# A change to a kernel

A Trainium2 kernel in Tile. Each change is traced through the code before it is run; then its result is given, and at the end why.

## The inputs

From the reference program:

~~~python
D_MODEL = 1024
BATCH = 1
SEQ = 256
DEPTH = 2
N_META = 16
CHUNK = 128
PAD = CHUNK - N_META
EPS = 1e-6
NEG_INF = -1e30
D_FF = 2816
FOX_HEADS = 8
FOX_DIM = 64
FOX_W = FOX_HEADS * FOX_DIM
GDN_HEADS = 4
GDN_DK = 128
GDN_DV = 128
GDN_CONV = 4
GDN_QKW = GDN_HEADS * GDN_DK
GDN_VW = GDN_HEADS * GDN_DV
GDN_QKV = 2 * GDN_QKW + GDN_VW
HYB_SIZES = (FOX_W, FOX_W, FOX_W, FOX_HEADS, GDN_QKV, GDN_HEADS, GDN_HEADS, GDN_VW)
HYB_IN = 3 * FOX_W + FOX_HEADS + GDN_QKV + 2 * GDN_HEADS + GDN_VW
MIX_W = FOX_W + GDN_VW
RWKV_HEAD = 64
RWKV_HEADS = D_MODEL // RWKV_HEAD
RWKV_DECAY_LORA = 64
RWKV_A_LORA = 64
RWKV_GATE_LORA = 160
RWKV_GN_EPS = 64e-5
_first_inputs = first_inputs
_narrow_inputs = first_inputs
ATTN_HEADS = 8
HEAD_DIM = 64
ATTN_W = ATTN_HEADS * 2 * HEAD_DIM
Q_BLOCK = 128
LRU_W = D_MODEL
LRU_BLOCKS = 8
LRU_BW = LRU_W // LRU_BLOCKS
LRU_C = 8.0
CONV_W = 4
N_BRANCH = 2
IN_COLS = 3 * ATTN_W + 2 * LRU_W + N_BRANCH * D_MODEL
PEER_HEADS = 8
N_KEYS = 128
def setup_inputs(seed=0):
    out = dict(first_inputs(seed))
    for name, value in second_inputs(seed + 1).items():
        if name != "x":
            out[name + "_2"] = value
    return out
def setup_inputs(seed=0):
    import zlib
    import numpy as np
    out = dict(_drawn_inputs(seed))
    spreads = {}
    factors = {'lambda_qk_2': 3.553,
     'subln_g_2': 29.877,
     'conv_b_2': 6.587,
     'gate_a_b_2': 23.674,
     'gate_x_b_2': 22.879}
    for name, (base, spread) in spreads.items():
        noise = np.random.default_rng([zlib.crc32(name.encode()), seed]).standard_normal(out[name].shape)
        drawn = base * np.exp(spread * noise) if base else spread * noise
        out[name] = __import__('jax').numpy.asarray(drawn.astype(out[name].dtype))
    for name, factor in factors.items():
        out[name] = (out[name] * factor).astype(out[name].dtype)
    return out
~~~

## The kernel

This version passes the check below. Parts that the changes do not touch are left out, as marked.

~~~python
import math
from contextlib import ExitStack, contextmanager
import numpy as np
import concourse.bass as bass
import concourse.tile as tile
from concourse import mybir
# ... lines 7 to 12 stand in the diff
AF = mybir.ActivationFunctionType
OP = mybir.AluOpType
AX = mybir.AxisListType
PSUM = bass.MemoryType.PSUM
P = 128
KT = 8
T1 = 272
NM = 16
# ... lines 21 to 28 left out
class Core:
    def __init__(self, tc, ctx, a):
# ... lines 31 to 33 left out
        self.wp = ctx.enter_context(tc.tile_pool(name="wp", bufs=2))
        self.xp = ctx.enter_context(tc.tile_pool(name="xp", bufs=2))
        self.tp = ctx.enter_context(tc.tile_pool(name="tp", bufs=3))
        self.ps = ctx.enter_context(tc.tile_pool(name="ps", bufs=4, space=PSUM))
        self.n, self.active, self.due, self.ahead = 0, [], [], []
# ... lines 39 to 47 left out
    def pmm(self, shape=(P, 512), tag="mm", bufs=3):
        return self.ps.tile(list(shape), F32, name=self.nm(tag), tag=tag, bufs=bufs)
    def wload(self, src, n, rows=P):
        nc = self.nc
        if self.ahead:
            return self.ahead.pop()
        w = self.wp.tile([P, n], F32, name=self.nm("w"), tag="w", bufs=WB)
        nc.sync.dma_start(w[:rows], src)
        hi, lo = [], []
        for s in range(0, n, 512):
            e = min(n, s + 512)
            wh = self.wp.tile([P, e - s], F32R, name=self.nm("wh"), tag="wh", bufs=4)[:rows]
            wl = self.wp.tile([P, e - s], F32R, name=self.nm("wl"), tag="wl", bufs=4)[:rows]
            self.at_s = nc.scalar.copy(wh, w[:rows, s:e])
            self.at_v = nc.vector.tensor_tensor(wl, w[:rows, s:e], wh, op=OP.subtract)
            hi.append(wh)
            lo.append(wl)
        return Halves(hi), Halves(lo)
# ... lines 66 to 78 left out
    def mm3(self, out, wh, wl, xh, xl, start, stop):
        mm = self.nc.tensor.matmul
        mm(out, wh, xh, start=start, stop=False)
        mm(out, wh, xl, start=False, stop=False)
        self.at_t = mm(out, wl, xh, start=False, stop=stop)
    def split(self, src, T, tag, bufs=2):
# ... lines 85 to 90 left out
    def rstd(self, h, T, n, eps, defer=lambda i, f: f()):
# ... lines 92 to 100 left out
        N = len(tiles)
# ... lines 102 to 112 left out
        def rows():
# ... lines 114 to 123 left out
        V = self.nc.vector
        i = r.bitcast(I32)
        V.tensor_scalar(i, m.bitcast(I32), 1, None, op0=OP.logical_shift_right)
        V.tensor_scalar(i, i, -1, 0x5F3759DF, op0=OP.mult, op1=OP.add)
        for _ in range(3):
# ... lines 129 to 131 left out
    def prep(self, h, g, T, eps=1e-6):
# ... lines 133 to 142 left out
    def cols(self, src, name, n=KT):
# ... lines 144 to 146 left out
    def ffn(self, h, g, w_in, w_out, T, lo=0):
        with ExitStack() as ctx:
            self._ffn(ctx, h, g, w_in, w_out, T, lo)
    def _ffn(self, ctx, h, g, w_in, w_out, T, lo):
# ... lines 151 to 153 left out
        N = T - lo
# ... lines 155 to 171 left out
        for j in range(22):
            ps = []
            for s in range(2):
                self.tick()
                wh, wl = self.wload(w_in[j, s], KT * P)
# ... lines 177 to 183 left out
        for m in range(KT):
            p = self.pmm()
            for q0, q1 in ((0, 8), (8, 15), (15, 22)):
                wh, wl = self.wload(w_out[m, :, q0 * P : q1 * P], (q1 - q0) * P)
# ... lines 188 to 192 left out
    K, M = w.shape
# ... lines 194 to 197 left out
    T, D = x.shape
# ... lines 199 to 253 left out
class Block1(Core):
# ... lines 255 to 278 left out
        nc.scalar.activation(e, e, AF.Exp, scale=-1.0)
# ... lines 280 to 291 left out
        nc, a, T = self.nc, self.a, T1
        with ExitStack() as ctx:
            self._hybrid(ctx, h, g)
    def _hybrid(self, ctx, h, g):
        nc, a, T = self.nc, self.a, T1
        hp = ctx.enter_context(self.tc.tile_pool(name=self.nm("hy"), bufs=1))
        V, S, G, M, TR = nc.vector, nc.scalar, nc.gpsimd, nc.tensor.matmul, nc.tensor.transpose
        nm, after, tick = self.nm, self.after, self.tick
        def ht(shape, name, dt=F32, tag=None, bufs=1):
            return hp.tile(list(shape), dt, name=nm(name), tag=tag or name, bufs=bufs)
        psm = lambda: self.pmm(tag="sm", bufs=4)
        ident, ones = self.ident, self.ones
        xh, xl, r = self.prep(h, g, T)
        mask = self.konst(hp, "mask", U8, 12)
# ... lines 306 to 320 left out
        og = self.cols_in(hp, a["hyb_o_gain"], 1)
        V.tensor_scalar(og, og, 0.5, None, op0=OP.mult)
# ... lines 323 to 327 left out
        def proj(j):
            tick()
            wh, wl = self.wload(a["hyb_w"][j], KT * P)
# ... lines 331 to 336 left out
        cols, lg = ht([P, 3, 12], "cols"), ht([P, 3, 12], "lg")
# ... lines 338 to 515 left out
        def gate(hd):
            p = proj(12 + hd)
            z = ht([P, T], "cy", bufs=2)
            V.tensor_tensor(z, p, r, op=OP.mult)
            th = ht([P, T], "cth", bufs=2)
            S.activation(th, z, AF.Tanh, scale=0.5)
            V.scalar_tensor_tensor(gz[:, hd], th, 1.0, z, op0=OP.add, op1=OP.mult)
# ... lines 523 to 534 left out
        oh, ol = [ht([P, 4, T], "ofh", F32R, tag="rawq")], [ht([P, 4, T], "ofl", F32R, tag="rawk")]
        def chunk(i):
            n = TILES[i][1]
            LT, N = lt[i], Ns[i]
            Tt, X = ht([P, 4, n], f"ivt{i}"), ht([P, 4, n], f"ivx{i}")
            yield from self.inverse(LT[:n], N[:n], Tt[:n], X[:n], mask, n, 4, int(math.log2(n)), psm)
        o_g = ht([P, 4, T], "og", tag="rawv")
        def recur():
            st = None
            for i, (t0, n) in enumerate(TILES):
# ... lines 545 to 577 left out
                if i < 2:
                    st = s2
# ... lines 580 to 605 left out
        def attend(j, i):
# ... lines 607 to 609 left out
            L = ht([P, 2, T], "L", bufs=3)
# ... lines 611 to 669 left out
        for m in range(KT):
            wh, wl = self.wload(a["hyb_w_out"][m], KT * P)
# ... lines 672 to 680 left out
    def inverse(self, LT, N, Tt, X, mask, n, H, levels, psm):
        nc = self.nc
        V, S, M = nc.vector, nc.scalar, nc.tensor.matmul
        ident = self.ident[:n, :n]
        v3 = lambda p: p[:n, : H * n].rearrange("p (a b) -> p a b", a=H)
        mk = lambda b, t=0: mask[:n, (7 * t + b) * P : (7 * t + b) * P + n].unsqueeze(1).to_broadcast([n, H, n])
        def flip(dst, src):
            p = psm()
            for q in range(H):
                nc.tensor.transpose(p[:n, q * n : (q + 1) * n], src[:, q], ident)
            S.copy(dst, v3(p))
        S.copy(N, ident.unsqueeze(1).to_broadcast([n, H, n]))
        V.copy_predicated(N, mk(0), LT)
        yield
        flip(Tt, N)
        yield
        for b in range(1, levels):
            p = psm()
            for q in range(H):
                M(p[:n, q * n : (q + 1) * n], LT[:, q], Tt[:, q], start=True, stop=True)
            S.copy(X, v3(p))
            yield
            p = psm()
            last = b == levels - 1
            for q in range(H):
                M(p[:n, q * n : (q + 1) * n], *((X[:, q], N[:, q]) if last else (N[:, q], X[:, q])), start=True, stop=True)
            if last:
                V.copy_predicated(N, mk(b), v3(p))
            else:
                V.copy_predicated(Tt, mk(b, 1), v3(p))
                yield
                flip(N, Tt)
                yield
    def base(self, LT, N, Tt, L, id64, mask, H):
        V, S = self.nc.vector, self.nc.scalar
# ... lines 716 to 741 stand in the diff
    def together(self, tasks, width, until=None, aside=None, once=False):
        active = self.active
        while tasks or active:
            while tasks and len(active) < width:
                active.append(tasks.pop(0))
            for t in list(active):
                if next(t, self) is self:
                    active.remove(t)
            if aside is not None and next(aside, self) is self:
                aside = None
            if once or until is not None and until not in active and until not in tasks:
                break
        for _ in aside or ():
            pass
    def weave(self, *parts):
        parts = [[g, n, 0] for g, n in zip(parts[::2], parts[1::2])]
        while parts:
            t = min(parts, key=lambda t: (t[2] + 0.5) / t[1])
            t[2] += 1
            if next(t[0], self) is self:
# ... lines 762 to 765 left out
    def _rwkv(self, ctx, h, g):
        nc, a, T = self.nc, self.a, T1
        V, S, G, M, TR = nc.vector, nc.scalar, nc.gpsimd, nc.tensor.matmul, nc.tensor.transpose
        nm = self.nm
        psm = lambda: self.pmm(tag="sm", bufs=4)
        op_ = ctx.enter_context(self.tc.tile_pool(name=nm("ro"), bufs=1))
        def mk(pool):
            def f(shape, name, dt=F32, tag=None, bufs=1):
                return pool.tile(list(shape), dt, name=nm(name), tag=tag or name, bufs=bufs)
            return f
        ot = mk(op_)
        NT = 256
# ... lines 778 to 790 left out
        BK = [ot([P, 4, P], f"BK{m}") for m in range(8)]
        AR = [ot([P, 4, P], f"AR{m}") for m in range(8)]
# ... lines 793 to 811 left out
        def project(name, m, x, n0):
            wh, wl = self.wload(a[name][m], KT * P)
# ... lines 814 to 817 left out
        with ExitStack() as c1:
# ... lines 819 to 845 left out
            def lora(name, n, x, lo=0):
                wh, wl = self.wload(a[name], KT * n)
# ... lines 848 to 964 left out
        with ExitStack() as c2_:
            p2 = c2_.enter_context(self.tc.tile_pool(name=nm("r2"), bufs=1))
            t2 = mk(p2)
            mask = self.konst(p2, "mask64", U8)
            gm = self.konst(p2, "gm")
            id64 = t2([P, 64], "id64")
            V.tensor_tensor(id64, ident[:, :64], ident[:, 64:], op=OP.add)
            halves = lambda t: t.rearrange("p (q r y) -> p r q y", r=2, y=64)
            four = lambda p: p[:, :256].rearrange("p (a b) -> p a b", a=4)
            def values():
                for m in range(KT):
                    wh, wl = self.wload(a["rwkv_w_v"][m], KT * P)
                    yield
                    p = self.pmm()
                    for k in range(KT):
                        self.mm3(p[:, :T], wh[:, k * P : (k + 1) * P], wl[:, k * P : (k + 1) * P], xv[0][k], xv[1][k], k == 0, k == KT - 1)
                        if k == 3:
                            yield
                    S.copy(vf[m], p[:, :T])
                    yield
            LK = t2([P, 16, 16], "LK0")[32:48]
            N0 = t2([P, 4, 64], "N0")
            def first():
                p = psm()
                for m in range(KT):
                    bcast(p[:, m * NM : (m + 1) * NM], rh[:, :NM], rl[:, :NM], m)
                x = c0[:, :, 0:3:2]
                V.tensor_tensor(x, x, p[:, :P].rearrange("p (m y) -> p m y", m=8).unsqueeze(2).to_broadcast([P, 8, 2, NM]), op=OP.mult)
                yield
                LT, Tt, X = (t2([P, 4, 64], f"{t}f") for t in ("LT", "Tt", "X"))
                for r_ in range(2):
                    b0 = 64 * r_
                    pl, pt, pk = psm(), psm(), psm()
                    V.memset(pl[:, :P], 0.0)
                    V.memset(pt[:, :P], 0.0)
                    for e in range(8):
                        q, j = 32 * (e % 4), e // 4
                        s = slice(j * 64 + q % 64, j * 64 + q % 64 + 16)
                        b_, k_, a_ = (c0[b0 : b0 + 64, e, x] for x in range(3))
                        M(pl[q : q + 16, s], b_, a_, start=True, stop=True)
                        M(pt[q : q + 16, s], a_, b_, start=True, stop=True)
                        M(pk[32:48, e * 16 : (e + 1) * 16], k_, a_, start=True, stop=True)
                    two = lambda t: t[:, 2 * r_ : 2 * r_ + 2].rearrange("p a b -> p (a b)")
                    S.copy(two(LT), pl[:, :P])
                    self.base(LT[:, 2 * r_ : 2 * r_ + 2], N0[:, 2 * r_ : 2 * r_ + 2], Tt[:, 2 * r_ : 2 * r_ + 2], pt[:, :P].rearrange("p (a b) -> p a b", a=2), id64, mask, 2)
                    V.tensor_tensor(LK[:, 8 * r_ : 8 * r_ + 8], pk[32:48, :128].rearrange("p (a b) -> p a b", a=8), gm[32:48, 32:48].unsqueeze(1).to_broadcast([16, 8, 16]), op=OP.mult)
                    yield
# ... lines 1012 to 1017 stand in the diff
                        p = psm()
                        bcast(p[:, :T], rh, rl, m)
                        for t in (AR, BK):
                            x = inner(t[m])
                            V.tensor_tensor(x, x, c4(p[:, NM:T]), op=OP.mult)
                        if m % 2:
                            yield
                z = turn[0] = (turn[0] + 1) % 2
                LT, Tt, X = (t2([P, 8, 64], f"{t}{z}") for t in ("LT", "Tt", "X"))
                N, gt = t2([P, 8, 64], "N", bufs=3), []
                for c in range(2):
                    ch = 2 * (i - 1) + c
                    ps = [psm() for _ in range(2)]
                    for q in range(4):
                        for r_ in range(2):
                            hs = slice(64 * r_, 64 * r_ + 64)
                            M(ps[r_][:, q * P : (q + 1) * P], BK[4 * g + q][hs, ch], AR[4 * g + q][hs, ch], start=True, stop=True)
                    x = t2([P, 8, P], f"G{c}", bufs=3)
                    for r_ in range(2):
                        V.tensor_tensor(x[:, 4 * r_ : 4 * r_ + 4], ps[r_].rearrange("p (a b) -> p a b", a=4), gm[:, (1 - c) * P : (2 - c) * P].unsqueeze(1).to_broadcast([P, 4, P]), op=OP.mult)
# ... lines 1038 to 1055 stand in the diff
            def start(g):
                UV, bk = t2([P, 512], f"UV0{g}"), t2([P, 4, P], f"bt{g}")
                U0, V0 = UV[:16], UV[32:48]
                G.memset(UV[:32], 0.0)
                G.memset(bk[:32], 0.0)
                p, p_ = psm(), psm()
                for q in range(4):
                    m, sl = 4 * g + q, slice(q * P, (q + 1) * P)
                    M(p[32:48, sl], vf[m][:, :NM], ident, start=True, stop=True)
# ... lines 1065 to 1067 left out
                for s in (slice(0, 16), slice(32, 48)):
                    V.tensor_copy(bk[s].rearrange("p a b -> p (a b)"), p_[s])
                yield
                Z0 = t2([P, 2, 64], f"Z0{g}")
# ... lines 1072 to 1078 left out
                ps = [psm() for _ in range(2)]
# ... lines 1080 to 1086 left out
                st = t2([P, 4, 64], "st", bufs=4)
                p = psm()
                for q in range(4):
                    for r_ in range(2):
                        M(p[64 * r_ : 64 * r_ + 64, q * 64 : (q + 1) * 64], bk[:48, q, 64 * r_ : 64 * r_ + 64], UV[:48, vc(q, r_)], start=True, stop=True)
                V.tensor_tensor(st, four(p), pc[:, 0, 4 * g : 4 * g + 4].unsqueeze(2).to_broadcast([P, 4, 64]), op=OP.mult)
                yield
                return st
            def chunks(g):
                st = yield from start(g)
                for i in (1, 2):
                    while (g, i) not in solved:
                        yield
                    N, gt = solved[g, i]
                    t0 = TILES[i][0]
                    UV = [t2([P, 8, 64], f"UV{c}{g}") for c in range(2)]
                    p = psm()
                    for q in range(4):
                        TR(p[:, q * P : (q + 1) * P], vf[4 * g + q][:, t0 : t0 + P], ident)
                    for c, cp in enumerate((S.copy, V.tensor_copy)):
# ... lines 1107 to 1117 stand in the diff
                        ch = 2 * (i - 1) + c
                        us, vs = us_[c], vs_[c]
                        ps = [psm() for _ in range(2)]
# ... lines 1121 to 1130 stand in the diff
                            for q in range(4):
                                TR(p[:, q * P : (q + 1) * P], BK[4 * g + q][:, ch], ident)
# ... lines 1133 to 1141 stand in the diff
                            p = psm()
                            for q in range(4):
                                for r_ in range(2):
                                    hs = slice(64 * r_, 64 * r_ + 64)
                                    M(p[hs, q * 64 : (q + 1) * 64], bt[:, q, hs], UV[c][:, 4 * r_ + q], start=True, stop=True)
                            s2 = t2([P, 4, 64], "st", bufs=4)
                            V.tensor_tensor(s2, four(p), st, op=OP.add)
                            V.tensor_tensor(s2, s2, pc[:, 1 + ch, 4 * g : 4 * g + 4].unsqueeze(2).to_broadcast([P, 4, 64]), op=OP.mult)
                            yield
                        ps = [psm() for _ in range(2)]
                        for r_ in range(2):
                            for q in range(4):
                                M(ps[r_][vs, q * 64 : (q + 1) * 64], gt[c][:, 4 * r_ + q, vs], UV[c][:, 4 * r_ + q], start=q == 0, stop=False, skip_group_check=True)
                        for q in range(4):
                            for r_ in range(2):
                                hs = slice(64 * r_, 64 * r_ + 64)
                                M(ps[r_][vs, q * 64 : (q + 1) * 64], AR[4 * g + q][hs, ch, vs], st[hs, q], start=False, stop=q == 3, skip_group_check=True)
                        for r_ in range(2):
                            (V.tensor_copy if r_ else S.copy)(halves(Y[vs])[:, r_], four(ps[r_][vs]))
                        if ch < 3:
                            st = s2
                        yield
                    freed[0] += 1
                    after.append(finish(g, i))
            oh, ol, gg = {}, {}, []
            def finish(g, i):
                sl, Y = slice((i - 1) * P, i * P), Ys[g, i]
                st, mv = t2([P, 8, 6], "gst", bufs=2), t2([P, 8, 2], "gmv", bufs=4)
                Y3 = Y.rearrange("p (a b) -> p a b", a=8)
                for s in range(8):
                    V.bn_stats(st[:, s], Y3[:, s])
                for s in range(8):
                    V.bn_aggr(mv[:, s], st[:, s])
                mean, rs = mv[:, :, 0], mv[:, :, 1]
                V.tensor_scalar(rs, rs, 64e-5, None, op0=OP.add)
                G.tensor_tensor(rs, rs, self.mhalf[:, :1].to_broadcast([P, 8]), op=OP.pow)
                V.tensor_tensor(Y3, Y3, mean.unsqueeze(2).to_broadcast([P, 8, 64]), op=OP.subtract)
# ... lines 1179 to 1182 left out
                vs = [vf[4 * g + q][:, NM:][:, sl] for q in range(4)]
                for q in range(4):
                    V.tensor_tensor(vs[q], vs[q], p[:, q * P : (q + 1) * P], op=OP.mult)
                V.tensor_tensor(Y3, Y3, rs.unsqueeze(2).to_broadcast([P, 8, 64]), op=OP.mult)
                yield
                p = psm()
                for q in range(4):
                    TR(p[:, q * P : (q + 1) * P], Y[:, q * P : (q + 1) * P], ident)
# ... lines 1191 to 1199 stand in the diff
                    V.scalar_tensor_tensor(t, t, col(LB, m), gg[m][:, sl], op0=OP.add, op1=OP.mult)
                    S.copy(oh[m][:, sl], t)
# ... lines 1202 to 1208 stand in the diff
                for m in range(8):
                    ms = slice(m * P, (m + 1) * P)
                    p = self.pmm()
                    self.mm3(p[:, :NT], g2[0][0][:, ms], g2[0][1][:, ms], gh[:, 0], gl[:, 0], True, False)
                    self.mm3(p[:, :NT], g2[1][0][:, ms], g2[1][1][:, ms], gh[:32, 1], gl[:32, 1], False, True)
                    t = self.xp.tile([P, T], F32, name=nm("gg"), tag=f"xh{m}", bufs=1)[:, :NT]
# ... lines 1215 to 1248 stand in the diff
    q = w_in
    small = np.concatenate([q[:, 1536:1544], q[:, 3080:3088]], 1)
    big = np.concatenate([q[:, 1544:3080], q[:, 3088:3600], q[:, 0:1536]], 1)
    return {
        "hyb_small": small.reshape(8, P, 16).transpose(1, 0, 2).reshape(P, 128),
        "hyb_w": blocks(big),
# ... lines 1255 to 1261 left out
def lay_rwkv(mu, w_r, w_k, w_v, w0, w1, w2, a0, a1, a2, g1, g2, k_k, k_a, r_k, ln_w, ln_b, w_o):
    vec = np.concatenate([colsof(v.reshape(-1)) for v in (a0, k_k, k_a, r_k, ln_w, ln_b)] + [colsof(mu[i]) for i in range(6)], 1)
    return {
# ... lines 1265 to 1273 left out
        "rwkv_w_k": blocks(w_k),
        "rwkv_w_r": blocks(w_r),
        "rwkv_w_v": blocks(w_v),
        "rwkv_w_o": blocks(w_o),
    }
# ... lines 1279 to 1284 stand in the diff
        self.c, self.x, self.g, self.b, self.eps = core, x, g, b, eps
        self.n = T2 + (2 if b is not None else 0)
        self.h, self.l, self.p = [], [], None
        self.st = core.tp.tile([P, 2, KT, 6], F32, name=core.nm("bst"), tag="sqa", bufs=1)
    def tiles(self, k):
        c = self.c
        return (c.xp.tile([P, T1], F32R, name=c.nm(t), tag=f"{t}{k}", bufs=1)[:, : self.n] for t in ("xh", "xl"))
    def add(self, k):
        nc, g = self.c.nc, self.g[:, k : k + 1]
        h, l = self.tiles(k)
        if self.b is not None:
            for n, v, f in ((0, self.g, 1.0), (1, self.b, self.scale)):
                e, v = slice(T2 + n, T2 + n + 1), v[:, k : k + 1]
                nc.scalar.activation(h[:, e], v, AF.Copy, scale=f)
                nc.vector.scalar_tensor_tensor(l[:, e], v, f, h[:, e], op0=OP.mult, op1=OP.subtract)
        nc.scalar.activation(h[:, :T2], self.x[k], AF.Copy, scale=g)
        nc.vector.scalar_tensor_tensor(l[:, :T2], self.x[k], g, h[:, :T2], op0=OP.mult, op1=OP.subtract)
        self.h.append(h)
        self.l.append(l)
    def stats(self, k):
        c = self.c
        if k % 2 == 0:
            self.p = c.pmm(tag="sm", bufs=4)
        for i in range(2):
            t = self.p[:, (2 * (k % 2) + i) * P : (2 * (k % 2) + i + 1) * P]
            c.nc.tensor.transpose(t, self.x[k][:, i * P : (i + 1) * P], c.ident)
            c.nc.vector.bn_stats(self.st[:, i, k], t)
    def rows(self):
# ... lines 1313 to 1337 left out
    def product(self, src, acc):
        c = self.c
        c.tick()
        wh, wl = c.wload(src, KT * P)
        p = c.pmm(tag="acc", bufs=1) if acc else c.pmm()
        for k in range(KT):
            s = slice(k * P, (k + 1) * P)
            c.mm3(p[:, : self.n], wh[:, s], wl[:, s], self.h[k], self.l[k], k == 0, k == KT - 1)
        return p[:, : self.n]
# ... lines 1347 to 1355 left out
        return nc.scalar.activation(t, t, f, scale=self.scale, bias=w[:, 1:2])
    def normed(self, k):
# ... lines 1358 to 1378 left out
    def lead(self, srcs, use, then, first=KT - 1):
        c, n = self.c, len(srcs)
        ps = []
# ... lines 1382 to 1401 left out
class Block2(Block1):
# ... lines 1403 to 1408 left out
    def _mixer(self, ctx, x, norm, l, lam_init):
        nc, a, T = self.nc, self.a, T2
        V, S, G, M, TR = nc.vector, nc.scalar, nc.gpsimd, nc.tensor.matmul, nc.tensor.transpose
        nm = self.nm
        mp = ctx.enter_context(self.tc.tile_pool(name=nm("mx"), bufs=1))
        def ht(shape, name, dt=F32, bufs=1):
            return mp.tile(list(shape), dt, name=nm(name), tag=name, bufs=bufs)
        psm = lambda: self.pmm(tag="sm", bufs=4)
        ident = self.ident
        gt = ht([P, 16, T], "gt")
# ... lines 1419 to 1429 left out
        after, tick, due = self.after, self.tick, self.due
        def block(name, j, yh, yl):
            tick()
            wh, wl = self.wload(a[name][j], KT * P)
# ... lines 1434 to 1477 left out
        st = ht([P, 8, T], "st")
# ... lines 1479 to 1524 left out
        def values(j):
            tick()
            w = [self.wload(a[f"m{l}_w_v"][j][:, f * 1024 : (f + 1) * 1024], 1024) for f in range(2)]
            p = self.pmm()
            for i in range(2):
                ts = slice(i * P, (i + 1) * P)
                for q in range(KT):
                    ws = slice(q % 4 * T, (q % 4 + 1) * T)
                    self.mm3(p[:, i * T : (i + 1) * T], xh[q][:, ts], xl[q][:, ts], w[q // 4][0][:, ws], w[q // 4][1][:, ws], q == 0, q == KT - 1)
            vt = ht([P, 2, T], "vt", bufs=2)
            S.copy(vt.rearrange("p a b -> p (a b)"), p)
            tick()
            return vt
# ... lines 1538 to 1566 left out
        def head(hd, vt):
# ... lines 1568 to 1571 left out
            def logits(i):
                nk = (i + 1) * P
                mx, sm = ht([P, 2], "mxx", bufs=2), ht([P, 2], "sm", bufs=2)
                L = ht([P, 2, T], "L", bufs=2)
# ... lines 1576 to 1589 left out
            def flip(i, L):
                p = psm()
                for i2 in range(i + 1):
                    TR(p[:, i2 * P : (i2 + 1) * P], L[:, 0, i2 * P : (i2 + 1) * P], ident)
                A = ht([P, 2, P], "pt", bufs=2)
                S.copy(A[:, : i + 1].rearrange("p a b -> p (a b)"), p[:, : (i + 1) * P])
                after(1, lambda: outs(i, A))
            def outs(i, A):
                p = psm()
                for i2 in range(i + 1):
                    M(p[:, :P], vt[:, i2, vs], A[:, i2], start=i2 == 0, stop=i2 == i)
                V.tensor_copy(ya[hd][:, i * P : (i + 1) * P], p[:, :P])
                if i:
                    sq = ht([P, T], "sq")
                    S.activation(sq, ya[hd], AF.Square)
                    after(1, lambda: norms(hd, sq))
# ... lines 1606 to 1608 left out
        def gate(q):
            last[0] = S.activation(gt[:, q], proj(40 + q), AF.Tanh, scale=0.5)
# ... lines 1611 to 1655 left out
    def _peer(self, ctx, x, norm, l, out):
        nc, a, T = self.nc, self.a, T2
        V, S, G, M, TR = nc.vector, nc.scalar, nc.gpsimd, nc.tensor.matmul, nc.tensor.transpose
        nm = self.nm
        pp = ctx.enter_context(self.tc.tile_pool(name=nm("pe"), bufs=1))
        def ht(shape, name, dt=F32, bufs=1):
            return pp.tile(list(shape), dt, name=nm(name), tag=name, bufs=bufs)
        psm = lambda: self.pmm(tag="sm", bufs=4)
        ident = self.ident
        act = ht([P, NB, T], "act")
        H = NB // 2
        def carve(c, shape, dt=F32):
# ... lines 1668 to 1694 left out
        def step():
            i = next(steps, -1)
            if i >= 0:
                while len(gens) <= i:
                    gens.append(topk(len(gens)))
                with self.behind():
                    next(gens[i])
        v16 = [carve(c, [16, 16]) for c in (75, 102)]
        x16 = [carve(c, [16, 16], U32) for c in (76, 103)]
        def query(j):
            self.tick()
            wh, wl = self.wload(a[f"p{l}_wq"][j], 1024)
            p = self.pmm()
            for k in range(KT):
                self.mm3(p[:, :T], wh[:, k * P : (k + 1) * P], wl[:, k * P : (k + 1) * P], xh[k], xl[k], k == 0, k == KT - 1)
            S.copy(qs(j), p[:, :T])
            self.after(1, lambda: scores(j, qs(j)))
            step()
        def top16(src, vals, idx):
            V.max(vals[:, :8], src)
            V.max_index(idx[:, :8], vals[:, :8], src)
# ... lines 1716 to 1722 stand in the diff
            t16, c16, d1 = carve(b0 + 4, [8, 16]), carve(b0 + 5, [8, 16], U32), carve(b0 + 6, [8, 15])
            xf, mx = carve(b0 + 7, [16, 16]), carve(b0 + 8, [8])
            cf, bf, ef = (carve(b0 + 8, [4, 8, 16])[:, n] for n in range(1, 4))
            ge, pr, p15 = carve(85, [8, 16, 15]), carve(93, [8, 16, 16]), carve(93, [8, 16, 15])
            pairs = [slice(q, q + 2) for q in range(0, 8, 2)]
            bc = lambda t, n: t.unsqueeze(2).to_broadcast([P, 8, n])
            sl = slice(i * P, (i + 1) * P)
            def flip(t):
                p = psm()
                TR(p[:, :P], t.rearrange("p a b -> p (a b)"), ident)
                return p[:, :P]
# ... lines 1734 to 1738 left out
            for a0, a1 in ((0, 1), (1, 2), (2, 3), (3, 4), (4, 5), (5, 8), (8, 16)):
# ... lines 1740 to 1742 left out
                V.tensor_tensor(cv, va[:, :, a0:a1].unsqueeze(3).to_broadcast(shp), vb[:, :, :nb].unsqueeze(2).to_broadcast(shp), op=OP.add)
                s += na * nb
            yield
            for hd in range(8):
                top16(cand[:, hd], t16[:, hd], c16[:, hd])
                if hd % 2:
                    yield
            V.tensor_copy(mx, t16[:, :, 0])
            V.tensor_tensor(t16, t16, bc(mx, 16), op=OP.subtract)
# ... lines 1752 to 1758 left out
            for n, hs in enumerate(pairs):
                V.tensor_tensor(ge[:, hs], cf[:, hs].unsqueeze(3).to_broadcast(shp), stt.unsqueeze(1).unsqueeze(1).to_broadcast(shp), op=OP.is_ge)
                V.tensor_tensor(p15[:, hs], ge[:, hs], ln.unsqueeze(1).unsqueeze(1).to_broadcast(shp), op=OP.mult)
                V.tensor_tensor(ge[:, hs], ge[:, hs], d1[:, hs].unsqueeze(2).to_broadcast(shp), op=OP.mult)
                if n % 2:
                    yield
            for n, hs in enumerate(pairs):
                V.tensor_reduce(bf[:, hs], p15[:, hs], axis=AX.X, op=OP.add)
                if n % 2:
                    yield
            V.tensor_tensor(bf, cf, bf, op=OP.subtract)
            shp = [P, 2, 16, 16]
            for n, hs in enumerate(pairs):
                V.tensor_tensor(pr[:, hs], bf[:, hs].unsqueeze(3).to_broadcast(shp), kc[:, :16].unsqueeze(1).unsqueeze(1).to_broadcast(shp), op=OP.is_equal)
                V.tensor_tensor(pr[:, hs], pr[:, hs], xb[:, hs].unsqueeze(2).to_broadcast(shp), op=OP.mult)
                if n % 2:
                    yield
            for n, hs in enumerate(pairs):
                V.tensor_reduce(ef[:, hs], ge[:, hs], axis=AX.X, op=OP.add)
                if n % 2:
                    yield
            V.tensor_tensor(ef, ef, xa[:, :, 0:1].to_broadcast([P, 8, 16]), op=OP.add)
            V.tensor_reduce(mx, t16, axis=AX.X, op=OP.add)
            V.reciprocal(mx, mx)
            V.tensor_tensor(t16, t16, bc(mx, 16), op=OP.mult)
            yield
            for n, hs in enumerate(pairs):
                V.tensor_reduce(cf[:, hs], pr[:, hs], axis=AX.X, op=OP.add)
                if n % 2:
# ... lines 1788 to 1804 stand in the diff
            o = COFF["iota"][0]
            nc.sync.dma_start(kc, a["consts"][:, o : o + P + 32])
            V.tensor_copy(iota2, kc[:, :P].unsqueeze(2).to_broadcast([P, P, 2]))
        self.after(4, numbers)
        def units(c):
            self.tick()
            wh, wl = self.wload(a[f"p{l}_u"][c], 1024)
            p = self.pmm()
            for k in range(KT):
                self.mm3(p[:, :T], wh[:, k * P : (k + 1) * P], wl[:, k * P : (k + 1) * P], xh[k], xl[k], k == 0, k == KT - 1)
            S.activation(act[:, c], p[:, :T], AF.Gelu_apprx_tanh)
# ... lines 1816 to 1842 stand in the diff
            def before(c):
                for n in due(c):
                    made.append((n, marks(f, n)))
            def after(c):
                for n, m in made:
                    rest.append((c, n, spread(*m)))
                made.clear()
                while rest and (rest[0][0] <= c - 2 or c >= 62):
                    _, n, p = rest.pop(0)
# ... lines 1852 to 1854 left out
        def outs(c):
            wh, wl = self.wload(a[f"p{l}_v"][c], 1024)
            ah = self.xp.tile([P, T], F32R, name=nm("ah"), tag=f"xh{4 + c % 4}", bufs=1)
            al = self.xp.tile([P, T], F32R, name=nm("al"), tag=f"xl{4 + c % 4}", bufs=1)
            S.copy(ah, act[:, c])
            V.tensor_tensor(al, act[:, c], ah, op=OP.subtract)
            return (wh, ah), (wh, al), (wl, ah)
        def add(c, m, parts):
            i, f = m // 4, m // 2 % 2
            for n, (w_, a_) in enumerate(parts):
                flags = dict(start=c == 0 and n == 0 and m % 2 == 0, stop=c == NB - 1 and n == 2, skip_group_check=True)
                if out is None:
                    M(po[m // 2][:, m % 2 * T : m % 2 * T + T], w_[:, m * P : (m + 1) * P], a_, **flags)
                elif m % 2 == 0:
                    M(po[m // 2], a_[:, i * P : (i + 1) * P], w_[:, f * 512 : f * 512 + 512], **flags)
        if out is not None:
            xt, gb = carve(0, [2, 1024]), carve(8, [2, 1024])
        def turn(m):
# ... lines 1873 to 1880 left out
        def last():
            parts = [outs(c) for c in (NB - 2, NB - 1)]
            mv = [carve(17 + 2 * i, [2]) for i in range(2)]
            for i in range(2):
                st = carve(16 + 2 * i, [2, 6])
# ... lines 1886 to 1908 left out
        before, after = weighing(0)
# ... lines 1910 to 1913 left out
        before, after = weighing(1)
# ... lines 1915 to 1954 left out
def body(tc, a, out):
    with ExitStack() as ctx:
# ... lines 1957 to 1960 left out
        with ExitStack() as c1:
            hp = c1.enter_context(tc.tile_pool(name="h", bufs=1))
# ... lines 1963 to 2009 left out
~~~

## The check

Each version is built for the chip and then run in the instruction-level simulator with its race detector on. The run must end, and the outputs must be finite and agree with the reference within bounds. A version can fail by a data race, a semaphore race, a deadlock, NaN or inf, wrong values, a read of memory that it has not written, or a refusal by the build. The simulator fills memory that was never written with NaN and refuses most reads of bytes that still belong to an earlier tile. Tile gives a tile its slot at its first write; tiles of one tag take their slots in the order in which the code first writes them, while other ready work may be reordered; a deadlock over slots is found when the kernel is built.

## Change 1, to the kernel above

~~~diff
--- before.py
+++ after.py
@@ -7,6 +7,7 @@
 F32 = mybir.dt.float32
 F32R = mybir.dt.float32r
 BF16 = mybir.dt.bfloat16
+F16 = mybir.dt.float16
 U32 = mybir.dt.uint32
 I32 = mybir.dt.int32
 U8 = mybir.dt.uint8
@@ -716,26 +717,31 @@
         for t, m, src in ((N, 0, LT), (Tt, 6, L)):
             S.copy(t, id64.unsqueeze(1).to_broadcast([P, H, 64]))
             V.copy_predicated(t, mask[:, m * 64 : (m + 1) * 64].unsqueeze(1).to_broadcast([P, H, 64]), src)
-    def doubled(self, LT, N, Tt, X, mask, H, levels, psm):
+    def doubled(self, LT, N, Tt, X, mask, H, levels, psm, cross=False):
         V, S, M = self.nc.vector, self.nc.scalar, self.nc.tensor.matmul
-        v3 = lambda p: p[:, : H * 64].rearrange("p (a b) -> p a b", a=H)
-        mk = lambda n: mask[:, n * 64 : (n + 1) * 64].unsqueeze(1).to_broadcast([P, H, 64])
-        def product(A, B):
-            p = psm()
-            for q in range(H):
-                for s in (slice(0, 64), slice(64, 128)):
-                    M(p[s, q * 64 : (q + 1) * 64], A[s, q], B[s, q], start=True, stop=True)
-            return v3(p)
+        two = (slice(0, 64), slice(64, 128))
+        def product(dst, A, B, rows, cols, use):
+            n = H // 2 if cross and rows != cols else H
+            ps = [psm() for _ in range(0, H, n)]
+            for q in range(n):
+                for s in range(2):
+                    for f, p in enumerate(ps):
+                        t = cross and q + f * n >= H // 2
+                        k, o = two[s ^ (t and rows)], two[s ^ (t and cols)]
+                        M(p[o, q * 64 : (q + 1) * 64], A[k, q + f * n], B[k, q + f * n], start=True, stop=True)
+            for f, p in enumerate(ps):
+                use(dst[:, f * n : (f + 1) * n], p[:, : n * 64].rearrange("p (a b) -> p a b", a=n))
+        mk = lambda n, h: mask[:, n * 64 : (n + 1) * 64].unsqueeze(1).to_broadcast([P, h, 64])
+        new = lambda n: lambda d, p: later.append((d, mk(n, d.shape[1]), p))
         for b in range(1, levels):
-            S.copy(X, product(LT, Tt))
+            later = []
+            product(X, LT, Tt, False, True, S.copy)
             yield
             if b < levels - 1:
-                t = product(N, X)
-                n = product(X, N)
-                V.copy_predicated(Tt, mk(6 + b), t)
-            else:
-                n = product(X, N)
-            V.copy_predicated(N, mk(b), n)
+                product(Tt, N, X, True, False, new(6 + b))
+            product(N, X, N, True, True, new(b))
+            for t in later:
+                V.copy_predicated(*t)
             yield
     def round(self, tasks):
         return [t for t in tasks if next(t, self) is not self]
@@ -1012,6 +1018,7 @@
                 yield from self.doubled(LT, N0, Tt, X, mask, 4, 4, psm)
             solved, turn, freed = {}, [0], [0]
             us_, vs_ = (slice(64, 128), slice(0, 64)), (slice(0, 64), slice(64, 128))
+            ns_ = (us_, vs_)
             def unit(g, i):
                 if i == 1:
                     for m in range(4 * g, 4 * g + 4):
@@ -1038,18 +1045,21 @@
                     S.copy(LT[us_[c]], x[us_[c], :, us_[c]])
                     gt.append(x)
                     yield
-                ps = [psm() for _ in range(2)]
+                ps = [psm() for _ in range(3)]
                 for q in range(4):
                     for c in range(2):
                         ch = 2 * (i - 1) + c
                         for r_ in range(2):
                             hs = slice(64 * r_, 64 * r_ + 64)
-                            M(ps[r_][us_[c], q * 64 : (q + 1) * 64], AR[4 * g + q][hs, ch, us_[c]], BK[4 * g + q][hs, ch, us_[c]], start=True, stop=True)
+                            a_, b_ = (t[4 * g + q][hs, ch, us_[c]] for t in (AR, BK))
+                            M(ps[r_][us_[c], q * 64 : (q + 1) * 64], a_, b_, start=True, stop=True)
+                            if r_:
+                                M(ps[2][vs_[c], q * 64 : (q + 1) * 64], b_, a_, start=True, stop=True)
                 for r_ in range(2):
                     h4 = slice(4 * r_, 4 * r_ + 4)
-                    self.base(LT[:, h4], N[:, h4], Tt[:, h4], four(ps[r_]), id64, mask, 4)
+                    self.base((LT[:, h4], four(ps[2]))[r_], N[:, h4], Tt[:, h4], four(ps[r_]), id64, mask, 4)
                 yield
-                yield from self.doubled(LT, N, Tt, X, mask, 8, 6, psm)
+                yield from self.doubled(LT, N, Tt, X, mask, 8, 6, psm, True)
                 solved[g, i] = N, gt
             Ys, after = {}, []
             vc = lambda q, r_: slice(q * P + 64 * r_, q * P + 64 * r_ + 64)
@@ -1107,11 +1117,13 @@
                         cp(UV[c][vs_[c]].rearrange("p (r q) y -> p r q y", r=2), halves(p[vs_[c]]))
                     yield
                     Z = t2([P, 8, 64], f"Z{g}")
-                    p = psm()
-                    for s in range(8):
+                    ps = [psm() for _ in range(2)]
+                    for q in range(4):
                         for c in range(2):
-                            M(p[us_[c], s * 64 : (s + 1) * 64], gt[c][vs_[c], s, us_[c]], UV[c][vs_[c], s], start=True, stop=True)
-                    S.copy(Z.rearrange("p a b -> p (a b)"), p)
+                            for r_ in range(2):
+                                M(ps[r_][ns_[r_][c], q * 64 : (q + 1) * 64], gt[c][vs_[c], 4 * r_ + q, us_[c]], UV[c][vs_[c], 4 * r_ + q], start=True, stop=True)
+                    for r_ in range(2):
+                        (V.tensor_copy if r_ else S.copy)(Z[:, 4 * r_ : 4 * r_ + 4], four(ps[r_]))
                     yield
                     Y = Ys[g, i] = t2([P, 512], f"Y{g}", bufs=2)
                     for c in range(2):
@@ -1121,10 +1133,10 @@
                         for q in range(4):
                             for r_ in range(2):
                                 hs = slice(64 * r_, 64 * r_ + 64)
-                                M(ps[r_][us, q * 64 : (q + 1) * 64], AR[4 * g + q][hs, ch, us], st[hs, q], start=True, stop=True)
+                                M(ps[r_][ns_[r_][c], q * 64 : (q + 1) * 64], AR[4 * g + q][hs, ch, us], st[hs, q], start=True, stop=True)
                         for r_ in range(2):
-                            z = Z[us, 4 * r_ : 4 * r_ + 4]
-                            V.tensor_tensor(z, four(ps[r_][us]), z, op=OP.add)
+                            z = Z[ns_[r_][c], 4 * r_ : 4 * r_ + 4]
+                            V.tensor_tensor(z, four(ps[r_][ns_[r_][c]]), z, op=OP.add)
                         if ch < 3:
                             bt = t2([P, 4, P], f"bt{g}")
                             p = psm()
@@ -1133,9 +1145,10 @@
                             S.copy(bt.rearrange("p a b -> p (a b)"), p)
                         yield
                         ps = [psm() for _ in range(2)]
+                        for q in range(4):
+                            for r_ in range(2):
+                                M(ps[r_][us, q * 64 : (q + 1) * 64], N[ns_[r_][c], 4 * r_ + q], Z[ns_[r_][c], 4 * r_ + q], start=True, stop=True)
                         for r_ in range(2):
-                            for q in range(4):
-                                M(ps[r_][us, q * 64 : (q + 1) * 64], N[us, 4 * r_ + q], Z[us, 4 * r_ + q], start=True, stop=True)
                             (S.copy if r_ else V.tensor_copy)(UV[c][us, 4 * r_ : 4 * r_ + 4], four(ps[r_][us]))
                         yield
                         if ch < 3:
@@ -1191,9 +1204,7 @@
                 for q in range(4):
                     m = 4 * g + q
                     if i == 1:
-                        if q % 2 == 0:
-                            x = t2([P, 2, NT], ("Tt0", "Tt1", "X0", "X1")[m // 2] + "o", F32R, ("Tt0", "Tt1", "X0", "X1")[m // 2])
-                        oh[m] = x[:, q % 2]
+                        oh[m] = t2([P, NT], f"oh{m}", F32R)
                         ol[m] = self.xp.tile([P, T], F32R, name=nm("ol"), tag=f"xl{m}", bufs=1)[:, :NT]
                     t = self.tp.tile([P, P], F32, name=nm("t"), tag="dg", bufs=2)
                     V.scalar_tensor_tensor(t, p[:, q * P : (q + 1) * P], col(LW, m), vs[q], op0=OP.mult, op1=OP.add)
@@ -1202,7 +1213,20 @@
                     V.tensor_tensor(ol[m][:, sl], t, oh[m][:, sl], op=OP.subtract)
                     if q == 1:
                         yield
+                ready.append((g, i))
                 yield
+            ready = []
+            def outs(g):
+                while (g, 1) not in ready or (g, 2) not in ready:
+                    yield
+                for m in range(KT):
+                    wh, wl = self.wload(a["rwkv_w_o"][m][:, g * 512 : g * 512 + 512], 512)
+                    p = self.pmm()
+                    for k in range(4):
+                        ks = slice(k * P, (k + 1) * P)
+                        self.mm3(p[:, :NT], wh[:, ks], wl[:, ks], oh[4 * g + k], ol[4 * g + k], k == 0, k == 3)
+                    V.tensor_tensor(h[m][:, NM:], p[:, :NT], h[m][:, NM:], op=OP.add)
+                    yield
             def gate():
                 g2 = [self.wload(a["rwkv_g2a"], 1024), self.wload(a["rwkv_g2b"], 1024, 32)]
                 yield
@@ -1215,34 +1239,34 @@
                     S.copy(t, p[:, :NT])
                     gg.append(t)
                     yield
-            val = values()
+            def filling():
+                for n, _ in enumerate(values()):
+                    valued[0] = n // 3
+                    yield
+                valued[0] = 8
+                yield from gate()
+                yield from outs(0)
+            valued = [0]
+            fill = filling()
             for _ in range(6):
-                next(val)
-            waiting = [(0, 1), (1, 1), (0, 2), (1, 2)]
-            active, chains, begun = [first()], [], 0
-            todo, later = [0, 1], []
-            fill = [val]
-            while fill or active or waiting or chains or todo or after:
+                next(fill)
+            waiting = [(0, 1), (0, 2), (1, 1), (1, 2)]
+            active, chains, begun, todo = [first()], [], 0, [0, 1]
+            while active or waiting or chains or todo or after:
                 while waiting and begun - len(solved) < 2 and begun - freed[0] < 3:
                     active.append(unit(*waiting.pop(0)))
                     begun += 1
                 active = self.round(active)
+                while todo and (todo[0], 1) in solved and valued[0] >= 4 * todo[0] + 4:
+                    chains.append(chunks(todo.pop(0)))
+                chains = self.round(chains)
+                if len(gg) == 8:
+                    after[:] = self.round(after)
                 for _ in range(2):
-                    fill = self.round(fill)
-                if not fill and not gg:
-                    fill = [gate()]
-                if val not in fill:
-                    while todo and (todo[0], 1) in solved:
-                        chains.append(chunks(todo.pop(0)))
-                    chains = self.round(chains)
-                if not active and not waiting and not fill:
-                    after[:] = self.round(after)
-            for m in range(KT):
-                wh, wl = self.wload(a["rwkv_w_o"][m], KT * P)
-                p = self.pmm()
-                for k in range(KT):
-                    self.mm3(p[:, :NT], wh[:, k * P : (k + 1) * P], wl[:, k * P : (k + 1) * P], oh[k], ol[k], k == 0, k == KT - 1)
-                V.tensor_tensor(h[m][:, NM:], p[:, :NT], h[m][:, NM:], op=OP.add)
+                    next(fill, None)
+            for g_ in (fill, outs(1)):
+                for _ in g_:
+                    pass
 def blocks(w):
     return wblocks(w).reshape(w.shape[1] // P, P, w.shape[0])
 def lay_hyb(w_in, fox_bf, conv, a_log, dt_bias, o_gain, w_out):
@@ -1279,6 +1303,7 @@
 T2 = 256
 ALPHA = (2.0 * 2) ** 0.25
 NB = 128
+GS = 2.0**14
 class Norm:
     def __init__(self, core, x, g, b, eps, scale=1.0):
         self.scale = scale
@@ -1716,7 +1741,7 @@
             V.match_replace(src, vals[:, :8], src, -3e38)
             V.max(vals[:, 8:], src)
             V.max_index(idx[:, 8:], vals[:, 8:], src)
-        i1T, i2T, gp = ht([P, T], "i1T", BF16), ht([P, T], "i2T", BF16), ht([P, T // 8, 3, 8], "gp", BF16)
+        i1T, i2T, gp = ht([P, T], "i1T", F16), ht([P, T], "i2T", F16), ht([P, T // 8, 2, 8], "gp", F16)
         def topk(i):
             b0 = (75, 102)[i]
             cand = carve(b0 + 2, [8, 50])
@@ -1788,17 +1813,13 @@
                     yield
             S.copy(i1T[:, sl], flip(ef))
             S.copy(i2T[:, sl], flip(cf))
-            p = flip(t16)
-            g = xf.rearrange("p a b -> p (a b)")[:, :P]
-            by8 = lambda t: t.rearrange("p (a b) -> p a b", b=8)
+            p = flip(t16).rearrange("p (a b) -> p a b", b=8)
             gq = lambda n: gp[:, i * 16 : i * 16 + 16, n]
-            S.copy(gq(0), by8(p))
-            V.tensor_tensor(by8(g), by8(p), gq(0), op=OP.subtract)
-            S.copy(gq(1), by8(g))
-            V.tensor_tensor(gq(2), by8(g), gq(1), op=OP.subtract)
+            S.activation(gq(0), p, AF.Copy, scale=GS)
+            V.scalar_tensor_tensor(gq(1), p, GS, gq(0), op0=OP.mult, op1=OP.subtract)
             yield
         xh, xl = norm.lead([a[f"p{l}_wq"][j] for j in range(LEAD)], led, a[f"p{l}_wq"][LEAD])
-        iota2 = ht([P, P, 2], "iota2", BF16)
+        iota2 = ht([P, P, 2], "iota2", F16)
         kc = carve(101, [P + 32])
         stt, ln = kc[:, P : P + 15], kc[:, P + 15 : P + 30]
         def numbers():
@@ -1816,27 +1837,27 @@
         def marks(f, n):
             ts = slice(8 * n, 8 * n + 8)
             two = lambda t: t.rearrange("p (a b) -> p a b", b=2)
-            o2 = ht([P, 4, P, 2], "o2", BF16, 2)
+            o2 = ht([P, 4, P, 2], "o2", F16, 2)
             V.tensor_tensor(o2, iota2.unsqueeze(1).to_broadcast([P, 4, P, 2]), two(i2T[:, ts]).unsqueeze(2).to_broadcast([P, 4, P, 2]), op=OP.is_equal)
-            o1 = ht([P, 4, H, 2], "o1", BF16, 2)
+            o1 = ht([P, 4, H, 2], "o1", F16, 2)
             V.tensor_tensor(o1, iota2[:, f * H : (f + 1) * H].unsqueeze(1).to_broadcast([P, 4, H, 2]), two(i1T[:, ts]).unsqueeze(2).to_broadcast([P, 4, H, 2]), op=OP.is_equal)
-            og = ht([P, 12, H, 2], "og", BF16, 2)
+            og = ht([P, 8, H, 2], "og", F16, 2)
             V.tensor_tensor(
-                og.rearrange("p (s a) c b -> p s a c b", s=3),
-                o1.unsqueeze(1).to_broadcast([P, 3, 4, H, 2]),
-                gp[:, n].rearrange("p s (a b) -> p s a b", b=2).unsqueeze(3).to_broadcast([P, 3, 4, H, 2]),
+                og.rearrange("p (s a) c b -> p s a c b", s=2),
+                o1.unsqueeze(1).to_broadcast([P, 2, 4, H, 2]),
+                gp[:, n].rearrange("p s (a b) -> p s a b", b=2).unsqueeze(3).to_broadcast([P, 2, 4, H, 2]),
                 op=OP.mult,
             )
             return o2, og
         def spread(o2, og):
             p = psm()
             for t in range(8):
-                for s in range(3):
-                    M(p[:, t * H : (t + 1) * H], o2[:, t // 2, :, t % 2], og[:, 4 * s + t // 2, :, t % 2], start=t == 0 and s == 0, stop=s == 2, skip_group_check=True)
+                for s in range(2):
+                    M(p[:, t * H : (t + 1) * H], o2[:, t // 2, :, t % 2], og[:, 4 * s + t // 2, :, t % 2], start=t == 0 and s == 0, stop=s == 1, skip_group_check=True)
             return p
         def apply(f, n, p):
             av = act[:, f * H : (f + 1) * H, 8 * n : 8 * n + 8]
-            V.tensor_tensor(av, p.rearrange("p (t c) -> p c t", t=8), av, op=OP.mult)
+            V.scalar_tensor_tensor(av, p.rearrange("p (t c) -> p c t", t=8), 1.0 / GS, av, op0=OP.mult, op1=OP.mult)
         def weighing(f):
             due = lambda c: range(32 * c // 60, min(32, 32 * (c + 1) // 60))
             made, rest = [], []
~~~

### Trace

Step 1. Hunks in order.
- `F16` is added.
- `doubled` gains `cross`: heads 4 to 7 may sit on the opposite 64 partitions, split over one or two `sm` banks.
- `ns_` is added.
- `unit` takes a third bank `ps[2]`, and `base` takes its source from that bank for `r_=1`.
- `chunks`: `Z`, its sum and the `N` product are placed by `ns_[r_][c]`.
- `finish`: `oh{m}` get their own tags instead of sharing `Tt0`/`X0`, and `ready` is filled.
- `outs(g)` splits the output projection into two K halves.
- The driver loop becomes one `filling` generator, and `waiting` is reordered.
- PEER: bf16 in three pieces becomes fp16 in two, scaled by `GS`.

Step 2. Do the partitions in `doubled` agree for the crossed heads?
- `base` with `r_=1` takes `four(ps[2])`, written at `ps[2][vs_[c]]`, so N of heads 4 to 7 lies on the swapped half. `Tt` and `LT` stay on `us_[c]`.
- X: `False, True` reads normal and writes swapped.
- Tt: `True, False` reads N and X swapped and writes normal.
- N: `True, True` reads and writes swapped.
- `two[s ^ (t and rows)]` is an integer index whether `t` is False or True.

The layout closes.

Step 3. Can two row tiles meet in one bank and quadrant? The Trainium skill (PSUM) says TensorE writes from different row tiles of one tiling mode into one bank × quadrant collide.
- When `rows != cols`, n is 4: bank 0 takes rows 0→0 and 64→64, bank 1 takes 0→64 and 64→0.
- N uses one bank, but always with row half equal to column half.
- `ps[2]` is written only with `hs` = 64:128.
- The Z product with r_=1 goes vs→vs in its own bank, and r_=0 goes vs→us in the other.
- The N·Z product has one bank per `r_`.

Every quadrant has a single row tile, so this closes.

Step 4. Do the `sm` slots last? A middle trip of `doubled` takes 2 banks for X, which the `S.copy` calls release, then 2 for Tt and 1 for N before the predicated copies: 3 of 4. The last trip takes 2, then 1. `unit` takes 3 and `base` reads them before the yield. No cycle appears.

Step 5. Are `ps[2]` and the raw values sound for N? Both `c` values fill all 128 partitions by 256 columns. `M(..., b_, a_)` has the orientation of `LT` from `BK`ᵀ`AR`, and `copy_predicated` selects the masked entries, as `first` does with its raw `LT`. This closes.

Step 6. What does the reordered `waiting` do? It was `(0,1),(1,1),(0,2),(1,2)` and is now `(0,1),(0,2),(1,1),(1,2)`. On the first driver trip `begun - len(solved) < 2` holds for 0 and for 1, so `unit(0,1)` and `unit(0,2)` both start. `active` is `[first, unit(0,1), unit(0,2)]`.

Who scales the columns of chunks 2 and 3? Only `if i == 1: for m in range(4 * g, 4 * g + 4)` does, with `V.tensor_tensor(x, x, c4(p[:, NM:T]), op=OP.mult)` over `AR` and `BK`. `p[:, NM:T]` has 272 − 16 = 256 columns, that is four chunks of 64, so the i=1 unit scales i=2's chunks too.

Step 7. The first round by hand.
- `unit(0,1)`: m=0 scales AR[0] and BK[0]. m=1 scales AR[1] and BK[1]. `if m % 2: yield` then suspends it.
- `unit(0,2)`: i is 2, so it skips the scaling. c=0 gives ch = 2·(2−1)+0 = 2. It issues `M(ps[r_][:, q * P : (q + 1) * P], BK[4 * g + q][hs, ch], AR[4 * g + q][hs, ch], ...)` for q = 0 to 3, copies G0 and LT, and yields.

For q=2 and q=3 this reads BK[2], BK[3], AR[2] and AR[3] before their multiplication, which is traced only in round 2. Tile takes dependences in trace order, so the later scaling becomes a write after a read. The old values are read on every schedule.

Could an earlier guard stop it? Under the old order `(0,2)` began only after a first unit was solved, by which time `(0,1)` had scaled all four. The new loop has no condition in its place. `inner` is left out, but its destination must match the four-chunk factor, and `first` applies the same factor to its own operands with `x = c0[:, :, 0:3:2]`.

Step 8. How does it spread? In round 2 `unit(0,1)` scales m=2 and 3 before `unit(0,2)` does c=1, so ch=3 is right. G0 and `LT` of ch=2 for heads q=2,3 stay unscaled, while the later `ps` products for `Tt` use scaled operands. N for r_=0 and `gt[0]` are therefore wrong. They feed Z, UV, Y and the states, then `oh` and `h`. All bytes are initialised and ordered, so no race or unwritten read results. The factor's size is unseen. An overflow through the inverse is conceivable, but nothing printed shows one.

Does group 1 suffer as well? `(1,1)` starts when the first unit is solved, which can be `(0,2)` because it has two steps fewer. `(1,2)` must wait for a second solve and a freed unit, so it starts well after `(1,1)` has scaled in two rounds. Group 0 is enough for the fault.

Step 9. The remaining places.
- `valued[0] = n // 3` counts finished `vf`, since `values` yields three times per m. Group 0 needs 4 and group 1 needs 8, which closes.
- `gate` holds four `wh` and four `wl`, the whole of both tags, but `filling` runs values, gate and `outs(0)` one after another, so no other `wload` intervenes.
- `finish` waits for `len(gg) == 8`, after which no reader of `xv` remains to be traced before `ol` takes `xl{m}`.
- `outs` reads `oh[4 * g + k]` with weight columns `g * 512`, which match. `ready` gets (g,2) only after that group's writes.
- `oh{m}` adds 8 KiB per partition. The pool total cannot be formed.

Step 10. PEER. Indices up to 127 are exact in fp16. A normalised weight times 2^14 is at most 16384, below the fp16 maximum. `gp` has 2 pieces, `og` has 8 = 2·4, the index `4 * s + t // 2` reaches 7, and `stop=s == 1` fits. `apply` divides by `GS`, with one PSUM and one SBUF input on VectorE. This closes.

Step 11. Weighing. The bank and partition rearrangement holds. The reordered start of `(0,2)` makes G0 of chunk 2 from unscaled `AR`/`BK` for two of the four q, on every schedule. The forecast is finite wrong outputs. Overflow inside the inverse ranks second, and the unsummed space third.

Verdict before the run: it gives wrong values (chance of passing: 7 in 100).

### Result

The version produced NaN or inf.

~~~text
NonfiniteError: sm_2843_13513 has 1 nan elements, 0.0030517578125%
~~~

## Trying a fix

Step 7 already found it: `unit(0,2)` reads unscaled `AR`/`BK`. The message's 1 nan at 0.0030517578125% implies 32768 elements, which fits a 128 by 256 `sm` view. Step 8's conceivable overflow is the likely link. Repair: `unit(g,2)` must wait for `unit(g,1)`'s scaling.

~~~diff
--- before.py
+++ after.py
@@ -1020,4 +1020,5 @@
             us_, vs_ = (slice(64, 128), slice(0, 64)), (slice(0, 64), slice(64, 128))
             ns_ = (us_, vs_)
+            scaled = set()
             def unit(g, i):
                 if i == 1:
@@ -1030,4 +1031,8 @@
                         if m % 2:
                             yield
+                if i == 1:
+                    scaled.add(g)
+                while g not in scaled:
+                    yield
                 z = turn[0] = (turn[0] + 1) % 2
                 LT, Tt, X = (t2([P, 8, 64], f"{t}{z}") for t in ("LT", "Tt", "X"))
~~~

`unit(0,2)` now yields until the third round, after all four pairs of group 0 are scaled, so every G0 and `LT` uses scaled operands. Each i=1 unit starts before its i=2 unit, so the wait ends. `turn` and the `N` slots are now taken in `waiting` order, and (1,2) follows the freed (0,1). Two units in step could expose a slot cycle, and the NaN may have hidden a later PEER fault; both rank low. Chance of passing: 85 in 100.

The patched version passed the check.

The pass confirms that `unit(0,2)` ran ahead of the scaling and that waiting on `scaled` cures it; where the NaN arose was not shown, and the patched version was not run on a chip. The patch gives up only the early start of an i=2 unit before its group's scaling, and keeps the new `waiting` order. `inner` is left out, so that the i=1 scaling covers chunks 2 and 3 rests on its 256-column factor. No run tested the PEER hunks alone. No other printed place shows the slip.

## Why change 1 failed

The rule is the code's own trace order: only the i=1 unit scales a group's `AR` and `BK`, so its i=2 unit must be traced after that. The old `waiting` order together with `begun - len(solved) < 2` gave this, since `(0, 2)` began only after a solved unit.

The raw `LT` is then multiplied in again at each of five trips. A chain in the 64-row inverse has up to 63 factors. `Tt` starts from scaled `ps`, so by the recurrence of the two products up to 47 of them are raw for r_=0 and 31 for r_=1. At raw magnitude 8, 8^47 = 2^141 is beyond fp32, and Inf gives NaN through inf − inf or inf × 0. That is likely; the magnitudes are not printed.

A chip would get the same instructions with unscaled operands, so it would be harmed too (not run).

The trace in hindsight. Steps 6 and 7 reached the cause, and their round-by-round count holds. The error is in step 8 and is carried into step 11. "An overflow through the inverse is conceivable, but nothing printed shows one" ranked NaN below finite wrong values without working out the growth.

The printed loop shows that growth: each trip of `for b in range(1, levels)` forms X from `LT` and `Tt`, then N from X and N, so the chain length about doubles. Step 8 treated the wrong factor as if it passed on linearly into Z, UV and Y.

Step 8 also names N as wrong only for r_=0. `base` does take the scaled `ps[2]` for r_=1, but `product(X, LT, Tt, ...)` reads `LT` for all eight heads, so N of r_=1 at q=2 and q=3 goes wrong too.

To carry over. When a reordered start of generators lets one unit read operands that another unit still has to normalise, check what consumes them. If that is a doubling triangular inverse, count the degree in the unscaled entries before choosing wrong values over NaN.
